# A change to a kernel

A Trainium2 kernel in raw Bass. Each change is traced through the code before it is run; then its result is given, and at the end why.

## The inputs

From the reference program:

~~~python
D_MODEL = 1024
BATCH = 1
SEQ = 128
DEPTH = 1
DEC_BATCH = 1
DEC_SEQ = 512
PAST_LEN = 128
GRID_W = 64
N_HEADS = 6
HEAD_DIM = 64
V_DIM = 2 * HEAD_DIM
ATTN_QK_WIDTH = N_HEADS * 2 * HEAD_DIM
ATTN_V_WIDTH = N_HEADS * V_DIM
N_FOURIER_GROUPS = 4
FOURIER_GROUP_DIM = 64
FOURIER_WIDTH = N_FOURIER_GROUPS * FOURIER_GROUP_DIM
IN_WIDTH = 2 * ATTN_QK_WIDTH + ATTN_V_WIDTH + FOURIER_WIDTH + 2 * D_MODEL
N_EXPERTS = 16
CAPACITY_FACTOR = 2
D_FF = 2816
ROPE_THETA = 10000.0
Q_BLOCK = 128
EPS = 1e-6
SUBLN_EPS = 1e-5
N_MOD = 6
kernel_name = 'hybrid_diffusion_diffattn_fnet_ec'
_drawn_inputs = setup_inputs
def setup_inputs(seed: int = 0) -> dict:
    key = jax.random.key(seed)
    ks = jax.random.split(key, 32)
    f32 = jnp.float32
    nrm = lambda k, shape, s: jax.random.normal(k, shape, f32) * s
    return {
        'x_prompt': nrm(ks[0], (BATCH, SEQ, D_MODEL), 1.0),
        'x_sample': nrm(ks[1], (DEC_BATCH, DEC_SEQ, D_MODEL), 1.0),
        'c': nrm(ks[2], (DEC_BATCH, D_MODEL), 1.0),
        'cache_k': nrm(ks[3], (DEC_BATCH, DEPTH, N_HEADS, PAST_LEN, 2 * HEAD_DIM), 1.0),
        'cache_v': nrm(ks[4], (DEC_BATCH, DEPTH, N_HEADS, PAST_LEN, V_DIM), 1.0),
        'c_ctx': nrm(ks[5], (D_MODEL,), 1.0),
        'w_mod': nrm(ks[6], (DEPTH, D_MODEL, N_MOD * D_MODEL), 0.5 * D_MODEL ** -0.5),
        'b_mod': nrm(ks[7], (DEPTH, N_MOD * D_MODEL), 0.02),
        'g_pre_mix': 1.0 + nrm(ks[8], (DEPTH, D_MODEL), 0.02),
        'g_post_mix': 1.0 + nrm(ks[9], (DEPTH, D_MODEL), 0.02),
        'g_pre_ffn': 1.0 + nrm(ks[10], (DEPTH, D_MODEL), 0.02),
        'g_post_ffn': 1.0 + nrm(ks[11], (DEPTH, D_MODEL), 0.02),
        'w_in': nrm(ks[12], (DEPTH, D_MODEL, IN_WIDTH), D_MODEL ** -0.5),
        'lam_q1': nrm(ks[13], (DEPTH, HEAD_DIM), 0.1),
        'lam_k1': nrm(ks[14], (DEPTH, HEAD_DIM), 0.1),
        'lam_q2': nrm(ks[15], (DEPTH, HEAD_DIM), 0.1),
        'lam_k2': nrm(ks[16], (DEPTH, HEAD_DIM), 0.1),
        'g_subln': 1.0 + nrm(ks[17], (DEPTH, V_DIM), 0.02),
        'w_proj_attn': nrm(ks[18], (DEPTH, ATTN_V_WIDTH, D_MODEL), ATTN_V_WIDTH ** -0.5),
        'w_proj_fourier': nrm(ks[19], (DEPTH, FOURIER_WIDTH, D_MODEL), FOURIER_WIDTH ** -0.5),
        'w_out': nrm(ks[20], (DEPTH, D_MODEL, D_MODEL), D_MODEL ** -0.5),
        'w_router': nrm(ks[21], (DEPTH, D_MODEL, N_EXPERTS), D_MODEL ** -0.5),
        'w_gate': nrm(ks[22], (DEPTH, N_EXPERTS, D_MODEL, D_FF), D_MODEL ** -0.5),
        'w_up': nrm(ks[23], (DEPTH, N_EXPERTS, D_MODEL, D_FF), D_MODEL ** -0.5),
        'w_down': nrm(ks[24], (DEPTH, N_EXPERTS, D_FF, D_MODEL), D_FF ** -0.5),
    }
def setup_inputs(seed=0):
    import zlib
    import numpy as np
    out = dict(_drawn_inputs(seed))
    spreads = {}
    factors = {'g_post_ffn': 8.0, 'lam_k1': 2.902, 'lam_k2': 2.874, 'g_subln': 3.295}
    for name, (base, spread) in spreads.items():
        noise = np.random.default_rng([zlib.crc32(name.encode()), seed]).standard_normal(out[name].shape)
        drawn = base * np.exp(spread * noise) if base else spread * noise
        out[name] = __import__('jax').numpy.asarray(drawn.astype(out[name].dtype))
    for name, factor in factors.items():
        out[name] = (out[name] * factor).astype(out[name].dtype)
    return out
~~~

## The kernel

This version passes the check below. Parts that the changes do not touch are left out, as marked.

~~~python
from contextlib import ExitStack
import math
import numpy as np
import concourse.bass as bass
from concourse import mybir
F32 = mybir.dt.float32
F32R = mybir.dt.float32r
U32 = mybir.dt.uint32
I32 = mybir.dt.int32
ALU = mybir.AluOpType
ACT = mybir.ActivationFunctionType
AXX = mybir.AxisListType.X
P = 128
D = 1024
KD = D // P
LAT = 512
CTX = 128
TOK = LAT + CTX
NT = TOK // P
NL = LAT // P
H = 6
DH = 64
# ... lines 23 to 26 left out
HS = LAT // 2
HC = HS + 1
KEYS = P + LAT + CTX
E_ = 16
# ... lines 31 to 35 left out
CL = 2 * LAT // E_
CC = 2 * CTX // E_
CT = CL + CC
NMOD = 6
# ... lines 40 to 46 left out
RS = 8
PAIRS = 17
CP = 96
# ... lines 50 to 52 left out
def constants():
    tok = np.arange(LAT)
    half = DH // 4
# ... lines 56 to 59 left out
    rope = np.stack([cos.reshape(LAT, DH), sin.reshape(LAT, DH)], 1)
    def dft(n):
        a = 2 * np.pi * (np.outer(np.arange(n), np.arange(n)) % n) / n
        return np.cos(a), np.sin(a)
    def seq(n):
        c, s = dft(n)
        return np.stack([c, s], 1) / math.sqrt(n * FD)
    c, s = dft(FD)
    chan = np.concatenate([np.kron(np.eye(2), c), np.kron(np.eye(2), -s)], 1)
# ... lines 69 to 75 stand in the diff
    parts = [np.eye(P, dtype=np.float32)]
    parts += [col(i[n]) for n in ("b_mod", "g_pre_mix", "g_post_mix", "g_pre_ffn", "g_post_ffn", "c", "c_ctx", "g_subln")]
    return np.concatenate(parts, 1)
def lam_rows(i):
    lam = np.concatenate([np.asarray(i[n])[0] for n in ("lam_q1", "lam_k1", "lam_q2", "lam_k2")])
    return np.tile(lam, (P, 1))
# ... lines 82 to 91 left out
    both = np.stack([np.asarray(w_gate)[0], np.asarray(w_up)[0]]).reshape(2, E_, KD, P, FF)
# ... lines 93 to 118 left out
def condition_rows(i):
    rows = np.concatenate([np.asarray(i["c"]).reshape(-1), np.asarray(i["c_ctx"]).reshape(-1)])
    return np.tile(rows, (P, 1))
def program(nc, a, o):
# ... lines 123 to 125 left out
    with ExitStack() as ctx:
        def at(name, off, shape, dt=F32):
            return nc.alloc_sbuf_tensor_at(name, shape, dt, offset=SB0 + off)
        def sem(name):
            return ctx.enter_context(nc.semaphore(name))
        ps = ctx.enter_context(nc.psum_tensor("ps", [P, 8, 512], F32))
        xn_dram = nc.dram_tensor("xn_dram", [4 * TOK, 256], F32)
        ysum_dram = nc.dram_tensor("ysum_dram", [TOK, D], F32)
        x1_dram = nc.dram_tensor("x1_dram", [2 * TOK, 512], F32)
        gg_dram = nc.dram_tensor("gg_dram", [2 * KD, P], F32)
        RING = 135168
# ... lines 137 to 143 left out
        x1 = at("x1", RING, [P, NT, D])
# ... lines 145 to 160 left out
        dftl = at("dftl", 110592, [P, NL, HC + HS])
        even = at("even", 122848, [P, 2, HC])
        dftc = at("dftc", 124928, [P, 2, CTX])
        chan = at("chan", 125952, [P, 256])
# ... lines 165 to 169 left out
        rope = at("rope", 126976, [P, NL, 2, DH])
# ... lines 171 to 185 left out
        ggrow = at("ggrow", 32768, [P, 2, D])
        row = [at(f"row{i}", o_, [P, D]) for i, o_ in enumerate((118784, 98304))]
# ... lines 188 to 215 left out
        xe = at("xe", E0, [P, 3, 256])
        xs = at("xs", E0 + 47104, [P, 3, 256])
        fG = at("fG", E0 + 11264, [E_, 3, 4, 32])
        yrA, yrB = at("yrA", E0 + 4096, [P, 512]), at("yrB", E0 + 6144, [P, 512])
        xeT = at("xeT", E0 + 8192, [P, KD, CP])
# ... lines 221 to 230 left out
        idxA, idxB = at("idxA", E0 + 51584, [P, E_], I32), at("idxB", E0 + 51648, [CC, 2, E_], I32)
        gA, gB = at("gA", E0 + 51776, [P, E_]), at("gB", E0 + 51840, [P, E_])
        idx_sA = at("idx_sA", E0 + 51904, [P, 1], I32)
# ... lines 234 to 241 stand in the diff
            off = S0[0]
            S0[0] += (int(np.prod(shape[1:])) * 4 + 31) // 32 * 32
            return at(name, off, shape, dt)
        par = small("par", [P, 225])
        ident, pT = par[:, 0:P], par[:, P:P + 97]
        w_r = small("w_r", [P, KD, E_])
        modT = small("modT", [P, NMOD * KD, 2])
        A1, A2 = small("A1", [P, 2, KD]), small("A2", [P, 2, KD])
# ... lines 250 to 253 left out
        ssy, rsy = small("ssy", [P, NT]), small("rsy", [P, NT])
        ss2, rs2 = small("ss2", [P, NT]), small("rs2", [P, NT])
        lsum, lexp, nlam = small("lsum", [P, 2]), small("lexp", [P, 2]), small("nlam", [P, 1])
        lneg, lden, lrec = small("lneg", [P, NT]), small("lden", [P, NT]), small("lrec", [P, NT])
        aff = [small(f"aff{i}", [P, E_]) for i in range(2)]
        work_c = small("work_c", [E_, CTX])
        idxT = small("idxT", [P, 3, E_], I32)
        idx_g = [small(f"idx_g{g}", [P, 1], I32) for g in range(3)]
        assert SB0 + S0[0] <= 229344, S0[0]
        G_PRE_MIX, G_POST_MIX, G_PRE_FFN, G_POST_FFN, C_COL = 48, 56, 64, 72, 80
        SH1, SC1, GT1, SH2, SC2, GT2 = (KD * i for i in range(NMOD))
        ld_par, ld_tab, ld_cache, ld_dft, ld_wo = (
            sem(n) for n in ("ld_par", "ld_tab", "ld_cache", "ld_dft", "ld_wo"))
        ld_x = [sem(f"ld_x{t}") for t in range(NT)]
# ... lines 268 to 294 left out
        gg_done, gg_ev = sem("gg_done"), sem("gg_ev")
        m_hi, m_lo, wo_hi_ready, wo_lo_ready = (sem(n) for n in ("m_hi", "m_lo", "wo_hi_ready", "wo_lo_ready"))
        y_done, y_used, x1_ready, x1_sq, x1_T = (
            sem(n) for n in ("y_done", "y_used", "x1_ready", "x1_sq", "x1_T"))
        h2_a, h2_v, lg_done, lneg_ready, lexp_ready, aff_ready, affT_done, affT_used = (
            sem(n) for n in ("h2_a", "h2_v", "lg_done", "lneg_ready", "lexp_ready", "aff_ready", "affT_done", "affT_used"))
        x2_stored = [sem(f"x2_stored{i}") for i in range(2)]
# ... lines 302 to 305 left out
        tab_ready, tabT_done, tab_set = sem("tab_ready"), sem("tabT_done"), sem("tab_set")
        yb_low, yb_high = sem("yb_low"), sem("yb_high")
        w_ld = [sem(f"w_ld{i}") for i in range(RS)]
# ... lines 309 to 315 stand in the diff
        f_sq, f_ready, out_stored, prompt_stored = (sem(n) for n in ("f_sq", "f_ready", "out_stored", "prompt_stored"))
        ctx_summed, ld_f, ld_half = sem("ctx_summed"), sem("ld_f"), sem("ld_half")
        x1_stored, gg_set, gg_stored, gg_loaded = (sem(n) for n in ("x1_stored", "gg_set", "gg_stored", "gg_loaded"))
# ... lines 319 to 321 left out
        row_rs, f_rs = sem("row_rs"), sem("f_rs")
        p_chain = sem("p_chain")
        v_chain = sem("v_chain")
        x_mul, x_add = sem("x_mul"), sem("x_add")
# ... lines 326 to 337 left out
        UNITS = [("f", 0, c, t) for t in (0, NL) for c in range(2)]
# ... lines 339 to 347 left out
        QK = [u for u, x in enumerate(UNITS) if x[0] in "qk"]
        MOD_AT, MOD_T_AT = {}, {}
        behind, slot = 0, 0
        for kind, i in FLOW[N_M1:]:
            if kind == "in":
                behind, slot = min(u for u, x in enumerate(UNITS) if x[1] == i) + 1, 0
# ... lines 354 to 402 left out
        def half_taken(eng, n):
            m, r = divmod(n, 6)
            eng.wait_ge(*((sig_done, 4 * m + r + 1) if r < 4 else (pf_ev, 2 * m + r - 3)))
        TILES = [NL] + list(range(NL))
        LATE = list(range(NL)) + [NL]
        LAST = [0, 1, 2, 3, NL]
        def mixed_rs(i):
# ... lines 410 to 415 stand in the diff
            return 1 if t == NL else 0
        def slab_multiplied(eng, kind, i):
            if kind == "in":
# ... lines 419 to 421 left out
        def val(e, per, c):
            return e[0] * per + (e[1] * per + c)
# ... lines 424 to 447 left out
        def weights(x):
# ... lines 449 to 451 left out
            m, half = pair_of[x]
# ... lines 453 to 481 left out
        def _(sp):
            sp.dma_start(par[:, :], a["small"]).then_inc(ld_par, 16)
            for t in TILES:
                src = a["x_prompt"][0] if t == NL else a["x_sample"][0, t * P:(t + 1) * P]
# ... lines 486 to 493 left out
            def load_slab(kind, i):
# ... lines 495 to 497 left out
                dst = slab_of(kind, i)
# ... lines 499 to 562 left out
            for t in LATE:
                src = a["x_prompt"][0] if t == NL else a["x_sample"][0, t * P:(t + 1) * P]
                sp.dma_start(x1[:, home(t), :], src).then_inc(ld_x[t], 16)
# ... lines 566 to 570 left out
                n = e % len(LAST_AT)
                sp.dma_start(last_block[n][:, :], w_dn_last[e]).then_inc(w_last_ld[n], 16)
            for n, pair in enumerate(PAIR_W):
# ... lines 574 to 579 stand in the diff
                if n == 6:
                    sp.wait_ge(x2_stored[1], 16 * (NT // 2))
# ... lines 582 to 591 stand in the diff
                    sp.dma_start(gg_l[:, :], rows.to_broadcast([P, D])).then_inc(gg_loaded, 16)
                if n >= RS:
                    sp.wait_ge(w_used, place[PAIR_W[n - RS][1]] + 1)
                dst = ring[n % RS]
                if kind == "d":
                    sp.dma_start(dst[:, :], w_dn[e, (sum(GD[:G]) + k) // 4]).then_inc(w_ld[n % RS], 16)
                elif G < 2:
                    sp.dma_start(dst[:, :], w_gu[e, (KD * G + k) // 2]).then_inc(w_ld[n % RS], 16)
                else:
                    sp.dma_start(dst[:, 0:3072], w_gu_rest[e, k // 2]).then_inc(w_ld[n % RS], 16)
                if n == RS - 1:
                    sp.wait_ge(y_used, NT)
# ... lines 604 to 606 left out
            for i, t in enumerate(LAST):
                sp.wait_ge(f_ready, i + 1)
                dst = y_prompt[0] if t == NL else y_sample[0, t * P:(t + 1) * P]
# ... lines 610 to 616 left out
        def _(pool):
            steps = [0]
            def link(ins):
                steps[0] += 1
                ins.then_inc(p_chain, 1)
                pool.wait_ge(p_chain, steps[0])
# ... lines 623 to 650 left out
            def gather(g, done):
                rows = xn_dram[0:4 * LAT, :] if g < 2 else xn_dram[:, :]
                pool.indirect_dma_start(xe[:, g, :], None, rows,
                                        bass.IndirectOffsetOnAxis(ap=idx_g[g][:, :], axis=0)).then_inc(done, 16)
            def residual_stored(t):
                dst = x1_dram[2 * t * P:2 * (t + 1) * P, :].rearrange("(p n) d -> p (n d)", n=2)
                pool.dma_start(dst, x1[:, home(t), :]).then_inc(x1_stored, 16)
# ... lines 658 to 686 stand in the diff
            def scatter():
                pool.indirect_dma_start(ysum_dram[:, :], bass.IndirectOffsetOnAxis(ap=idx_r[:, :], axis=0), yr[0:CT, :], None,
                                        compute_op=ALU.add).then_inc(scattered, 16)
# ... lines 690 to 696 stand in the diff
            first_rows(1)
            pool.wait_ge(tab_set, 1)
            pool.wait_ge(gg_set, 1)
            pool.dma_start(gg_dram[:, :], ggT[:, :]).then_inc(gg_stored, 16)
            with pool.Fori(0, E_ - 2) as e:
                pool.wait_ge(xs_ready, e + 2)
# ... lines 703 to 709 stand in the diff
                pool.wait_ge(scattered, e * 16 + NT * 16)
                pool.sem_inc(pool_turn, 1)
                pool.tensor_copy(idx_r[:, :], idxR[:, bass.ds(e, 1)]).then_inc(idxs_set, 1)
                pool.wait_ge(idxs_set, e + 1)
                pool.sem_inc(pool_turn, 1)
                pool.wait_ge(yr_ready, e * 2 + 2)
                pool.sem_inc(pool_turn, 1)
# ... lines 717 to 765 left out
        def _(pe):
            def mm(out, lhsT, rhs, first, last, **kw):
                return pe.matmul(out, lhsT, rhs, start=first, stop=last, **kw)
# ... lines 769 to 945 left out
            def gate_piece(n):
                m, j, x, k = PIECES[n]
                half, s = 6 * m + 2 * j + x, 2 * m + j
# ... lines 949 to 989 left out
            for m in range(KD):
# ... lines 991 to 1003 left out
                if m == 0:
# ... lines 1005 to 1007 left out
                    for c in range(2):
                        for k in range(KD):
                            last = pe.transpose(ps[:, 4 + 2 * c + k // 4, (k % 4) * P:(k % 4 + 1) * P],
                                                GG1[:, c, k:k + 1].to_broadcast([P, P]), ident)
                    last.then_inc(gg_done, 1)
            def out_proj(i, s0, s1):
                t = LATE[i]
                if s0 == 0:
                    if i == 0:
# ... lines 1017 to 1029 stand in the diff
                    last = mm(out, hi, wo_lo[:, k, n * 512:(n + 1) * 512], False, k == KD - 1)
                if s1 == 2 * KD:
                    last.then_inc(y_done, 1)
            def x1_T_(i):
                pe.wait_ge(x1_ready, i + 1)
                if i >= 1:
                    pe.wait_ge(h2_a, i)
                    pe.wait_ge(h2_v, i)
                for k in range(KD):
                    last = pe.transpose(ps[:, 4 + k // 4, (k % 4) * P:(k % 4 + 1) * P],
                                        x1[:, home(LATE[i]), k * P:(k + 1) * P], ident)
                last.then_inc(x1_T, 1)
            def router(i):
                pe.wait_ge(h2_a, i + 1)
# ... lines 1044 to 1049 left out
            def aff_T(i):
                t = LATE[i]
                pe.wait_ge(aff_ready, i + 1)
                if t == NL:
                    pe.wait_ge(affT_used, 1)
                dst = ps[0:E_, 7, P:2 * P] if t == NL else ps[0:E_, 7, t * P:(t + 1) * P]
                pe.transpose(dst, aff[i % 2][:, :], ident).then_inc(affT_done, 1)
# ... lines 1057 to 1062 left out
            out_proj(1, 8, 16)
            out_proj(2, 0, 8)
            x1_T_(1)
            out_proj(2, 8, 10)
            router(0)
            out_proj(2, 10, 16)
# ... lines 1069 to 1103 stand in the diff
            def gate_up(e, G):
                n = 2 * GW[G]
                for k in range(KD):
                    if k == 0 and G == 0:
                        pe.wait_ge(x_add, val(e, 2, 3))
                    if k == 0 and G == 2:
                        pe.wait_ge(hid_ready, val(e, NGRP, 1))
                    elif k == 0 and not is_first(e):
                        pe.wait_ge(hid_ready, val(e, NGRP, 0 if G == 0 else -1))
# ... lines 1113 to 1118 left out
            def down(e, G):
                pe.wait_ge(hidT_ready, val(e, NGRP, G + 1))
# ... lines 1121 to 1148 left out
            def first_part(G, ks, groups):
                n = 2 * GW[G]
                for k in ks:
                    w = arrived(("gu", 0, G, k))
                    for g in groups:
                        for x in range(4):
                            last = mm(ps[32 * x:32 * x + 32, group_bank(G) + g, 0:n], xeT[:, k, 32 * g:32 * g + 32],
# ... lines 1156 to 1187 stand in the diff
                    first_gate_up()
                else:
                    gate_up(e, 0)
# ... lines 1191 to 1198 left out
        def _(act):
# ... lines 1200 to 1225 left out
            def modulated(k, c, c0, c1):
                return act.activation(hT[:, k, c0:c1], hT[:, k, c0:c1], ACT.Identity, bias=modT[:, SH1 + k, c:c + 1],
                                      scale=A1[:, c, k:k + 1])
# ... lines 1229 to 1391 left out
            def scale_rows():
# ... lines 1393 to 1395 left out
                for b in range(4):
                    act.activation(ggrow[:, b // 2, (b % 2) * 512:(b % 2 + 1) * 512], ps[:, 4 + b, :],
                                   ACT.Copy).then_inc(gg_ev, 1)
            def merged_high(m):
                act.wait_ge(mg_ev, m + 1)
                act.wait_ge(gate_done, 6 * KD)
                act.activation(mT_hi[:, :, m, :], mT[:, m, :].rearrange("p (t c) -> p t c", c=P), ACT.Copy).then_inc(m_hi, 1)
            def out_high(k):
                act.wait_ge(ld_wo, 16)
                act.activation(wo_hi[:, k, :], wo_sb[:, k, :], ACT.Copy).then_inc(wo_hi_ready, 1)
            for m in range(KD):
# ... lines 1407 to 1410 left out
                    scale_rows()
                if 2 <= m < 6:
                    out_high(2 * m - 4)
# ... lines 1414 to 1420 stand in the diff
                act.wait_ge(x1_ready, i + 1)
                act.activation(row[i % 2][:, :], x1[:, home(LATE[i]), :], ACT.Square,
                               accum_out=ss2[:, i:i + 1]).then_inc(x1_sq, 1)
            def quarters(i):
                act.wait_ge(row_rs, residual_rs(i))
                if i >= 2:
                    act.wait_ge(x2_stored[i % 2], 16 * (i // 2))
                dst = xq[i % 2][:, :].rearrange("p (x f c) -> p f x c", x=4, f=KD)
                src = x1[:, home(LATE[i]), :].rearrange("p (f x c) -> p f x c", f=KD, x=4)
                act.activation(dst, src, ACT.Copy, scale=rs2[:, i:i + 1]).then_inc(xq_ready, 1)
            def h2_high(i):
                act.wait_ge(x1_T, i + 1)
                if i >= 2:
                    act.wait_ge(lg_done, i - 1)
                act.activation(h2T[i % 2][:, 4:KD, :], ps[:, 5, :].rearrange("p (k t) -> p k t", k=4), ACT.Copy).then_inc(h2_a, 1)
            def l_exp(i):
# ... lines 1437 to 1442 stand in the diff
                y_square(i)
                x1_square(i)
                h2_high(i)
# ... lines 1446 to 1449 left out
            l_exp(1)
            x1_square(3)
            l_exp(2)
# ... lines 1453 to 1462 stand in the diff
            l_exp(4)
            def silu(e, G):
                act.wait_ge(w_used, used_up("gu", e, G))
                if G > 0 or not is_first(e):
                    act.wait_ge(hid_ready, val(e, NGRP, G))
                b = group_bank(G)
                act.activation(sil[:, :, 0:GW[G]], ps[:, b:b + 3, 0:GW[G]], ACT.Silu).then_inc(sil_ready, 1)
            def result_out(e):
                act.wait_ge(w_used, used_up("d", e, 2))
                act.wait_ge(scattered, val(e, 16, 16 * NT))
                for n in range(2):
                    last = act.activation(yr[0:CL, 512 * n:512 * n + 512], ps[CL * n:CL * n + CL, 3, :], ACT.Copy,
                                          scale=gA[CL * n:CL * n + CL, bass.ds(number(e), 1)])
                last.then_inc(yr_ready, 1)
                for n in range(2):
                    last = act.activation(yr[CL:CT, 512 * n:512 * n + 512], ps[32 * n:32 * n + CC, 4, :], ACT.Copy,
                                          scale=gB[32 * n:32 * n + CC, bass.ds(number(e), 1)])
# ... lines 1480 to 1518 left out
            act.activation(f_dump[0:64, 512:1024], yrB[0:64, :], ACT.Square, scale=D ** -0.5,
                           accum_out=ssz[0:64, 1:2]).then_inc(f_sq, 1)
# ... lines 1521 to 1523 left out
        def _(dve):
            steps = [0]
            def link(ins):
                steps[0] += 1
                ins.then_inc(v_chain, 1)
                dve.wait_ge(v_chain, steps[0])
# ... lines 1530 to 1782 left out
            for c in range(2):
                dve.tensor_tensor(w_s[:, c, :, :], w_r[:, :, :],
                                  modT[:, SH2:SH2 + KD, c:c + 1].to_broadcast([P, KD, E_]), ALU.mult)
                last = dve.tensor_tensor(w_g[:, c, :, :], w_r[:, :, :],
                                         A2[:, c, :].unsqueeze(2).to_broadcast([P, KD, E_]), ALU.mult)
            link(last)
            for c in range(2):
                last = dve.tensor_reduce(s_part[:, c, :], w_s[:, c, :, :].rearrange("p k e -> p e k"), AXX, ALU.add)
# ... lines 1791 to 1797 stand in the diff
                dve.wait_ge(row_rs, mixed_rs(i))
                dve.scalar_tensor_tensor(row[i % 2][:, :], ps[:, b:b + 2, :].rearrange("p b n -> p (b n)"),
                                         rsy[:, i:i + 1], ggrow[:, cond(t), :], ALU.mult, ALU.mult).then_inc(y_used, 1)
                dve.wait_ge(y_used, i + 1)
                dve.tensor_tensor(x1[:, home(t), :], x1[:, home(t), :], row[i % 2][:, :], ALU.add).then_inc(x1_ready, 1)
            def h2_low(i):
                dve.wait_ge(x1_T, i + 1)
                if i >= 2:
                    dve.wait_ge(lg_done, i - 1)
                dve.tensor_copy(h2T[i % 2][:, 0:4, :], ps[:, 4, :].rearrange("p (k t) -> p k t", k=4)).then_inc(h2_v, 1)
            def l_max(i):
                c = cond(LATE[i])
                dve.wait_ge(lg_done, i + 1)
                dve.wait_ge(row_rs, residual_rs(i))
                link(dve.scalar_tensor_tensor(lg[i % 2][:, :], ps[:, 6, 0:E_], rs2[:, i:i + 1], s_row[:, c, :], ALU.mult, ALU.add))
                dve.tensor_reduce(lneg[:, i:i + 1], lg[i % 2][:, :], AXX, ALU.max, negate=True).then_inc(lneg_ready, 1)
            def affinity(i):
                dve.wait_ge(lexp_ready, i + 1)
# ... lines 1816 to 1821 stand in the diff
                link(dve.max_index(i8, v8, work[:, 0:n]))
                if more:
                    link(dve.match_replace(work[:, 0:n], v8, work[:, 0:n], -1.0))
            residual(0)
            h2_low(0)
            dve.wait_ge(shift_done, 1)
            link(dve.tensor_copy(s_row[:, :, :], ps[:, 6, 64:64 + 2 * E_].rearrange("p (c e) -> p c e", c=2)))
            residual(1)
            h2_low(1)
            l_max(0)
            affinity(0)
# ... lines 1833 to 1845 stand in the diff
            def scaled(c, g0, g1):
                src = xs[:, g0:g1, :].rearrange("p g (f j) -> p f g j", f=KD)
                dst = xeT[:, :, 32 * g0:32 * g1].rearrange("p f (g j) -> p f g j", j=32)
                gain_ = A2[:, c, :].unsqueeze(2).unsqueeze(3).to_broadcast([P, KD, g1 - g0, 32])
                dve.tensor_tensor(dst, src, gain_, ALU.mult).then_inc(x_mul, 1)
            def shifted(c, g0, g1):
# ... lines 1852 to 1890 stand in the diff
            link(dve.tensor_copy(work_c[:, :], ps[0:E_, 7, P:2 * P]))
            for r in range(CC // 8):
                choose(work_c, CTX, CL, r, r < CC // 8 - 1)
            for x in range(4):
                for n in range(2):
                    last = dve.tensor_scalar(fG[:, 2, x, CC * n:CC * (n + 1)], topi[:, CL:CT], 4.0, float(4 * LAT + x),
# ... lines 1897 to 1907 stand in the diff
            for n in range(2):
                dve.tensor_scalar(fA[:, n * CL:(n + 1) * CL], topf[:, 0:CL], 2.0, float(n), ALU.mult, ALU.add)
                dve.tensor_scalar(fB[:, n, :], topf[:, CL:CT], 2.0, float(n), ALU.mult, ALU.add)
                dve.tensor_copy(vA[:, n * CL:(n + 1) * CL], topv[:, 0:CL])
            for n in range(4):
# ... lines 1913 to 1919 stand in the diff
                dve.tensor_scalar(idx_oB[n][:, :], ps[0:CC, 4, (5 + n) * E_ - 1:(5 + n) * E_], -2.0 * LAT, None, ALU.add)
            dve.tensor_copy(ggT[:, :], ps[0:2 * KD, 4, 256:256 + P]).then_inc(gg_set, 1)
# ... lines 1922 to 1940 stand in the diff
                dve.wait_ge(sil_ready, val(e, NGRP, G + 1))
                if G > 0 or not is_first(e):
                    dve.wait_ge(hidT_ready, val(e, NGRP, G))
                n, b = GW[G], group_bank(G)
                dve.tensor_tensor(hid[:, :, 0:n], sil[:, :, 0:n], ps[:, b:b + 3, n:2 * n], ALU.mult).then_inc(hid_ready, 1)
            def turned(e, G):
                dve.wait_ge(hid_ready, val(e, NGRP, G + 1))
                dve.transpose(hidT[G][:, :, :], hid[:, :, 0:GW[G]]).then_inc(hidT_ready, 1)
            def result_sum(e):
                dve.wait_ge(w_used, used_up("d", e, 2))
                dve.tensor_copy(yb[CL:CT, :], ps[CL + 32:CT + 32, 4, :]).then_inc(yb_high, 1)
                dve.wait_ge(yb_high, val(e, 1, 1))
                dve.wait_ge(yb_low, val(e, 1, 1))
                scale = gB[CL:CT, bass.ds(number(e), 1)]
                dve.scalar_tensor_tensor(yr[CL:CT, 0:512], ps[CL:CT, 4, :], scale, yr[CL:CT, 0:512], ALU.mult, ALU.add)
                dve.scalar_tensor_tensor(yr[CL:CT, 512:D], yb[CL:CT, :], scale, yr[CL:CT, 512:D],
                                         ALU.mult, ALU.add).then_inc(yr_ready, 1)
# ... lines 1958 to 2060 left out
~~~

## The check

Each version is built for the chip and then run in the instruction-level simulator with its race detector on. The run must end, and the outputs must be finite and agree with the reference within bounds. A version can fail by a data race, a semaphore race, a deadlock, NaN or inf, wrong values, a read of memory that it has not written, or a refusal by the build. The simulator fills memory that was never written with NaN and refuses most reads of bytes that still belong to an earlier tile. The race detector takes semaphore waits and drains, with what follows from them, as order. Queue order serves between TensorE's matmuls and transposes, except in the row-tile case below; on another engine it does not order a compute instruction's write after an earlier compute instruction's read, whatever the distance. It also counts as data races, when nothing orders them, two engines on one PSUM bank and 32-partition quadrant, reads included; two matmuls from different row tiles of one tiling mode into one bank and quadrant; and two Pool instructions in which different Q7 cores both read or both write the same 16 partitions, the cores being counted from each operand's start partition. A wait on an engine's compute instruction covers its earlier compute instructions. Most reads of SBUF or PSUM bytes last written under another tensor's name are refused, padding included.

## Change 1, to the kernel above

~~~diff
--- before.py
+++ after.py
@@ -69,7 +69,9 @@
     rope = rope.reshape(NL, P, 2 * DH).transpose(1, 0, 2)
     long = seq(LAT)
     half = np.concatenate([long[:, 0, 0:HC], long[:, 1, 0:HS]], 1).reshape(NL, P, HC + HS).transpose(1, 0, 2)
-    return {"rope": rope, "dftl": half, "dftc": seq(CTX), "chan": chan}
+    earlier = np.arange(P)[None, :] < np.arange(P)[:, None]
+    order = np.concatenate([np.tile(np.arange(CL), (P, 1)), earlier], 1)
+    return {"rope": rope, "dftl": half, "dftc": seq(CTX), "chan": chan, "order": order}
 def small_columns(i):
     def col(v):
         return np.asarray(v, dtype=np.float32).reshape(-1, P).T
@@ -234,8 +236,15 @@
         idx_r, idxR = at("idx_r", E0 + 52032, [CT, 1], I32), at("idxR", E0 + 52064, [CT, E_], I32)
         idx_sB = [at(f"idx_sB{n}", E0 + 51936 + 32 * n, [CC, 1], I32) for n in range(2)]
         work = at("work", 131072, [E_, LAT])
-        topv = at("topv", 117120, [E_, CT])
-        topi = at("topi", 117440, [E_, CT], U32)
+        topv = at("topv", 133120, [E_, CT])
+        topi = at("topi", 133440, [E_, CT], U32)
+        order = at("order", 106496, [P, CL + P])
+        places, earlier = order[:, 0:CL], order[:, CL:CL + P]
+        a0, rank = at("a0", 107264, [P, NL]), at("rank", 107296, [P, NL])
+        counts5 = at("counts5", 107328, [P, NL, 5])
+        onehot = at("onehot", 107424, [P, NL, CL])
+        chosen = at("chosen", 108448, [P, 512])
+        compared = at("compared", 108448, [P, 20 * P], mybir.dt.bfloat16)
         topf = at("topf", E0 + 49792, [E_, CT])
         S0 = [E0 + 53248]
         def small(name, shape, dt=F32):
@@ -309,7 +318,9 @@
         w_last_ld = [sem(f"w_last_ld{i}") for i in range(len(LAST_AT))]
         idxg_set, idxs_set, gathered, scattered = (
             sem(n) for n in ("idxg_set", "idxs_set", "gathered", "scattered"))
-        first_gathered, first_turned, y_scaled = sem("first_gathered"), sem("first_turned"), sem("y_scaled")
+        ld_order, a0_ready, a0_spread, counted, onehot_ready = (
+            sem(n) for n in ("ld_order", "a0_ready", "a0_spread", "counted", "onehot_ready"))
+        first_chosen, chosen_copied, first_T = sem("first_chosen"), sem("chosen_copied"), sem("first_T")
         pool_turn = sem("pool_turn")
         xs_ready, sil_ready, hid_ready, yr_ready = (
             sem(n) for n in ("xs_ready", "sil_ready", "hid_ready", "yr_ready"))
@@ -410,6 +421,8 @@
             return NT + 2 * i + 1
         def residual_rs(i):
             return NT + 2 * i + 2
+        def y_bank(i):
+            return 3 if LATE[i] == NL else 2 * (i % 2)
         def home(t):
             return t if t == NL else NL - 1 - t
         def cond(t):
@@ -574,6 +587,7 @@
                 kind, e, G, k = pair[0]
                 if n == 2:
                     sp.wait_ge(mg_ev, KD)
+                    sp.dma_start(order[:, :], a["order"]).then_inc(ld_order, 16)
                     sp.wait_ge(y_done, 4)
                 if n == 3:
                     sp.wait_ge(y_done, NT)
@@ -582,10 +596,10 @@
                     sp.wait_ge(x1_sq, NL)
                     sp.wait_ge(lg_done, NL)
                 if n == RS - 1:
-                    sp.wait_ge(tabT_done, 4)
+                    sp.wait_ge(first_T, 1)
                     sp.wait_ge(x1_sq, NT)
                     sp.wait_ge(x2_stored[0], 16 * ((NT + 1) // 2))
-                    sp.wait_ge(lg_done, NT)
+                    sp.wait_ge(lexp_ready, NT)
                 if n == 4 * PAIRS:
                     sp.wait_ge(gg_stored, 16)
                     rows = gg_dram[0:KD, :].rearrange("(o k) p -> o (k p)", o=1)
@@ -658,29 +672,16 @@
             for i, t in enumerate(LATE):
                 pool.wait_ge(row_sq, NT + i + 1)
                 rstd(rsy[:, i:i + 1], ssy[:, i:i + 1], D, EPS).then_inc(row_rs, 1)
-                if t == NL:
-                    for x in range(2):
-                        pool.wait_ge(x2_stored[x], 32)
-                    pool.wait_ge(idxg_set, 1)
-                    gather(0, first_gathered)
-                    pool.wait_ge(gg_ev, 4)
-                    pool.wait_ge(y_scaled, 1)
-                    pool.tensor_tensor(row[0][:, :], row[0][:, :], ggrow[:, 1, :], ALU.mult).then_inc(y_used, 1)
-                    pool.wait_ge(ld_x[NL], 32)
-                    pool.wait_ge(y_used, NT)
-                    pool.tensor_tensor(x1[:, home(NL), :], x1[:, home(NL), :], row[0][:, :], ALU.add).then_inc(x1_ready, 1)
                 pool.wait_ge(x1_sq, i + 1)
                 rstd(rs2[:, i:i + 1], ss2[:, i:i + 1], D, EPS).then_inc(row_rs, 1)
-                if t == NL:
-                    pool.wait_ge(idxg_set, 2)
-                    gather(1, first_gathered)
                 pool.wait_ge(xq_ready, i + 1)
                 dst = xn_dram[4 * t * P:4 * (t + 1) * P, :].rearrange("(p x) d -> p (x d)", x=4)
                 pool.dma_start(dst, xq[i % 2][:, :]).then_inc(x2_stored[i % 2], 16)
                 if t < NL:
                     residual_stored(t)
             pool.wait_ge(x2_stored[0], 16 * ((NT + 1) // 2))
-            pool.wait_ge(idxg_set, 3)
+            pool.wait_ge(x2_stored[1], 16 * (NT // 2))
+            pool.wait_ge(idxg_set, 1)
             gather(2, gathered)
             residual_stored(NL)
             pool.wait_ge(tab_set, 1)
@@ -690,7 +691,7 @@
             def first_rows(e):
                 for g in range(3):
                     pool.tensor_copy(idx_g[g][:, :], idxT[:, g, e:e + 1]).then_inc(idxg_set, 1)
-                pool.wait_ge(idxg_set, 3 * e + 3)
+                pool.wait_ge(idxg_set, 3 * e + 1)
                 for g in range(3):
                     gather(g, gathered)
             pool.wait_ge(xs_ready, 1)
@@ -703,7 +704,7 @@
                 pool.sem_inc(pool_turn, 1)
                 for g in range(3):
                     pool.tensor_copy(idx_g[g][:, :], idxT[:, g, bass.ds(e + 2, 1)]).then_inc(idxg_set, 1)
-                pool.wait_ge(idxg_set, e * 3 + 9)
+                pool.wait_ge(idxg_set, e * 3 + 7)
                 pool.sem_inc(pool_turn, 1)
                 for g in range(3):
                     gather(g, gathered)
@@ -1017,13 +1018,13 @@
                         pe.wait_ge(gg_ev, 4)
                         pe.wait_ge(mg_ev, KD - 1)
                     if i >= 2:
-                        pe.wait_ge(y_used, i - 1)
+                        pe.wait_ge(y_used, i if t == NL else i - 1)
                 for s in range(s0, s1):
                     n, k = divmod(s, KD)
                     if i == 0 and n == 0:
                         pe.wait_ge(m_lo, k + 1)
                         pe.wait_ge(wo_lo_ready, k + 1)
-                    out = ps[:, 2 * (i % 2) + n, :]
+                    out = ps[:, y_bank(i) + n, :]
                     hi, lo = mT_hi[:, t, k, :], mT_lo[:, k, t * P:(t + 1) * P]
                     mm(out, hi, wo_hi[:, k, n * 512:(n + 1) * 512], k == 0, False)
                     mm(out, lo, wo_hi[:, k, n * 512:(n + 1) * 512], False, False)
@@ -1069,35 +1070,55 @@
             out_proj(3, 0, 8)
             x1_T_(2)
             out_proj(3, 8, 16)
+            def a0_rows(t):
+                if t == 0:
+                    pe.wait_ge(y_used, NL)
+                pe.wait_ge(a0_ready, t + 1)
+                pe.transpose(ps[:, 2, t * P:(t + 1) * P], a0[:, t:t + 1].to_broadcast([P, P]), ident).then_inc(a0_spread, 1)
+            def choose_first():
+                pe.wait_ge(onehot_ready, 1)
+                for t in range(NL):
+                    for x in range(4):
+                        half, g = divmod(x, 2)
+                        last = mm(ps[32 * x:32 * x + 32, 1, :], onehot[:, t, 32 * g:32 * g + 32],
+                                  x1[:, home(t), 512 * half:512 * half + 512], t == 0, t == NL - 1)
+                last.then_inc(first_chosen, 1)
+            def first_turn():
+                pe.wait_ge(chosen_copied, 1)
+                for c in range(4):
+                    last = pe.transpose(ps[:, 2, c * P:(c + 1) * P], chosen[:, c * P:(c + 1) * P], ident)
+                last.then_inc(first_T, 1)
             router(1)
             aff_T(0)
-            out_proj(4, 0, 1)
             router(2)
-            out_proj(4, 1, 2)
             x1_T_(3)
-            out_proj(4, 2, 3)
+            a0_rows(0)
+            a0_rows(1)
+            out_proj(4, 0, 2)
             aff_T(1)
+            a0_rows(2)
             router(3)
-            out_proj(4, 3, 5)
+            out_proj(4, 2, 5)
             aff_T(2)
+            a0_rows(3)
             aff_T(3)
-            out_proj(4, 5, 16)
+            out_proj(4, 5, 8)
+            choose_first()
+            out_proj(4, 8, 11)
+            first_turn()
+            out_proj(4, 11, 16)
             def rows_T(bank_, g):
                 return pe.transpose(ps[:, bank_, g * E_:(g + 1) * E_], fG[:, g, :, :].rearrange("e x j -> e (x j)"),
                                     par[0:E_, 0:E_])
             def tables_T():
                 pe.transpose(ps[0:2 * KD, 4, 256:256 + P], GG2[:, :, :].rearrange("p c k -> p (c k)"), ident)
-                pe.wait_ge(tab_ready, 4)
+                pe.wait_ge(tab_ready, 3)
                 pe.transpose(ps[:, 4, 0:E_], fA[:, :], par[0:E_, 0:E_])
                 for n in range(2):
                     pe.transpose(ps[0:CC, 4, (4 + n) * E_:(5 + n) * E_], fB[:, n, :], par[0:E_, 0:E_])
                 pe.transpose(ps[:, 4, 2 * E_:3 * E_], vA[:, :], par[0:E_, 0:E_])
                 pe.transpose(ps[0:CT, 4, 6 * E_:7 * E_], topf[:, :], par[0:E_, 0:E_])
                 pe.transpose(ps[:, 4, 3 * E_:4 * E_], vB[:, :], par[0:E_, 0:E_]).then_inc(tabT_done, 1)
-            pe.wait_ge(affT_used, 1)
-            pe.wait_ge(tab_ready, 1)
-            rows_T(7, 0).then_inc(tabT_done, 1)
-            x1_T_(NT - 1)
             def arrived(x):
                 wait_weights(pe, x)
                 return weights(x)
@@ -1156,32 +1177,33 @@
                                       w[:, x * n:(x + 1) * n], k == 0, k == KD - 1)
                     if 2 in groups:
                         last.then_inc(w_used, 1)
-            def second_rows():
+            def context_rows():
+                pe.wait_ge(tab_ready, 1)
+                rows_T(3, 2).then_inc(tabT_done, 1)
+            def latent_rows():
                 pe.wait_ge(tab_ready, 2)
-                rows_T(7, 1).then_inc(tabT_done, 1)
-            def context_rows():
-                pe.wait_ge(tab_ready, 3)
-                rows_T(3, 2).then_inc(tabT_done, 1)
+                for g in range(2):
+                    last = rows_T(7, g)
+                last.then_inc(tabT_done, 1)
             def first_gate_up():
-                pe.wait_ge(x_add, 1)
-                first_part(0, range(1), (0,))
-                second_rows()
-                first_part(0, range(1, 3), (0,))
+                pe.wait_ge(x_add, 2)
+                first_part(0, range(3), (0, 1))
+                x1_T_(NT - 1)
+                first_part(0, range(3, 4), (0, 1))
                 router(NT - 1)
-                first_part(0, range(3, 7), (0,))
+                first_part(0, range(4, 5), (0, 1))
                 aff_T(NT - 1)
-                first_part(0, range(7, KD), (0,))
-                first_part(1, range(2), (0,))
+                first_part(0, range(5, 7), (0, 1))
                 context_rows()
-                first_part(1, range(2, 4), (0,))
-                pe.wait_ge(x_add, 2)
-                first_part(0, range(4), (1,))
-                tables_T()
-                first_part(0, range(4, KD), (1,))
+                first_part(0, range(7, KD), (0, 1))
+                first_part(1, range(3), (0, 1))
+                latent_rows()
+                first_part(1, range(3, 4), (0, 1))
                 pe.wait_ge(x_add, 3)
                 first_part(0, range(KD), (2,))
+                tables_T()
                 for k in range(KD):
-                    first_part(1, (k,), (1, 2) if k < 4 else (0, 1, 2))
+                    first_part(1, (k,), (2,) if k < 4 else (0, 1, 2))
                 pe.wait_ge(tab_set, 1)
             def multiply_expert(e):
                 if is_first(e):
@@ -1414,7 +1436,7 @@
                     out_high(2 * m - 3)
             def y_square(i):
                 act.wait_ge(y_done, i + 1)
-                b = 2 * (i % 2)
+                b = y_bank(i)
                 act.activation(row[i % 2][:, :], ps[:, b:b + 2, :].rearrange("p b n -> p (b n)"), ACT.Square, scale=0.5,
                                accum_out=ssy[:, i:i + 1]).then_inc(row_sq, 1)
             def x1_square(i):
@@ -1437,6 +1459,7 @@
                 act.wait_ge(lneg_ready, i + 1)
                 if i >= 2:
                     act.wait_ge(affT_done, i - 1)
+                    act.wait_ge(a0_ready, i - 1)
                 act.activation(aff[i % 2][:, :], lg[i % 2][:, :], ACT.Exp, bias=lneg[:, i:i + 1],
                                accum_out=lden[:, i:i + 1]).then_inc(lexp_ready, 1)
             for i in range(NL - 1):
@@ -1453,10 +1476,14 @@
             h2_high(3)
             quarters(3)
             l_exp(3)
+            act.wait_ge(first_chosen, 1)
+            act.activation(chosen[:, :], ps[:, 1, :], ACT.Copy).then_inc(chosen_copied, 1)
+            act.wait_ge(first_T, 1)
+            for c in range(4):
+                last = act.activation(xeT[:, 4 + c, 0:CL], ps[:, 2, c * P + CL:(c + 1) * P], ACT.Identity,
+                                      bias=modT[:, SH2 + 4 + c, 0:1], scale=A2[:, 0, 4 + c:5 + c])
+            last.then_inc(x_add, 1)
             y_square(4)
-            act.wait_ge(row_rs, mixed_rs(NT - 1))
-            act.activation(row[0][:, :], ps[:, 0:2, :].rearrange("p b n -> p (b n)"), ACT.Copy,
-                           scale=rsy[:, 4:5]).then_inc(y_scaled, 1)
             x1_square(4)
             h2_high(4)
             quarters(4)
@@ -1791,7 +1818,7 @@
             last.then_inc(wr_ready, 1)
             def residual(i):
                 t = LATE[i]
-                b = 2 * (i % 2)
+                b = y_bank(i)
                 if i == 0:
                     dve.wait_ge(gg_ev, 4)
                 dve.wait_ge(ld_x[t], 32)
@@ -1816,6 +1843,9 @@
                 link(dve.reciprocal(lrec[:, i:i + 1], lden[:, i:i + 1]))
                 dve.tensor_scalar(aff[i % 2][:, :], aff[i % 2][:, :], lrec[:, i:i + 1], None,
                                   ALU.mult).then_inc(aff_ready, 1)
+                if i < NL:
+                    dve.wait_ge(aff_ready, i + 1)
+                    dve.tensor_copy(a0[:, i:i + 1], aff[i % 2][:, 0:1]).then_inc(a0_ready, 1)
             def choose(work, n, c0, r, more):
                 v8, i8 = topv[:, c0 + 8 * r:c0 + 8 * r + 8], topi[:, c0 + 8 * r:c0 + 8 * r + 8]
                 link(dve.max(v8, work[:, 0:n]))
@@ -1833,13 +1863,49 @@
             residual(2)
             h2_low(2)
             l_max(1)
+            dumped = [0]
+            def compare(t, n0, n1, slot, op, within=None):
+                out = compared[:, dumped[0]:dumped[0] + (n1 - n0) * P]
+                dumped[0] += (n1 - n0) * P
+                there = ps[:, 2, n0 * P:n1 * P]
+                if within is None:
+                    done = dve.tensor_scalar(out, there, a0[:, t:t + 1], None, op, ALU.add,
+                                             accum_out=counts5[:, t, slot:slot + 1])
+                else:
+                    done = dve.scalar_tensor_tensor(out, there, a0[:, t:t + 1], within, op, ALU.mult,
+                                                    accum_out=counts5[:, t, slot:slot + 1])
+                return done
             residual(3)
             affinity(1)
             l_max(2)
             h2_low(3)
             affinity(2)
+            link(dve.memset(counts5[:, :, :], 0.0))
+            dve.wait_ge(ld_order, 16)
+            dve.wait_ge(a0_spread, 2)
+            compare(0, 0, 2, 0, ALU.is_gt)
+            compare(0, 0, 1, 3, ALU.is_equal, earlier)
+            compare(1, 0, 1, 4, ALU.is_ge)
+            compare(1, 1, 2, 0, ALU.is_gt)
+            compare(1, 1, 2, 3, ALU.is_equal, earlier)
             l_max(3)
+            dve.wait_ge(a0_spread, 3)
+            compare(0, 2, 3, 1, ALU.is_gt)
+            compare(1, 2, 3, 1, ALU.is_gt)
+            compare(2, 0, 2, 4, ALU.is_ge)
+            compare(2, 2, 3, 1, ALU.is_gt)
+            compare(2, 2, 3, 3, ALU.is_equal, earlier)
             affinity(3)
+            dve.wait_ge(a0_spread, 4)
+            for t in range(NL):
+                compare(t, 3, 4, 2, ALU.is_gt)
+            compare(3, 0, 3, 4, ALU.is_ge)
+            link(compare(3, 3, 4, 3, ALU.is_equal, earlier))
+            dve.tensor_reduce(rank[:, :], counts5[:, :, :], AXX, ALU.add).then_inc(counted, 1)
+            dve.wait_ge(counted, 1)
+            for t in range(NL):
+                last = dve.tensor_scalar(onehot[:, t, :], places, rank[:, t:t + 1], rs2[:, t:t + 1], ALU.is_equal, ALU.mult)
+            last.then_inc(onehot_ready, 1)
             dve.wait_ge(affT_done, NL)
             dve.tensor_copy(work[:, :], ps[0:E_, 7, :]).then_inc(affT_used, 1)
             dve.wait_ge(affT_used, 1)
@@ -1852,39 +1918,27 @@
                 dst = xeT[:, :, 32 * g0:32 * g1]
                 shift = modT[:, SH2:SH2 + KD, c:c + 1].to_broadcast([P, KD, 32 * (g1 - g0)])
                 dve.tensor_tensor(dst, dst, shift, ALU.add).then_inc(x_add, 1)
-            def first_tokens(g):
-                c = g // 2
-                src, dst = xe[:, g, :], xs[:, g, :]
-                dve.transpose(dst, src).then_inc(xs_ready if c else first_turned, 1)
-                dve.wait_ge(*((xs_ready, 1) if c else (first_turned, g + 1)))
-                scaled(c, g, g + 1)
-                dve.wait_ge(x_mul, g + 1)
-                shifted(c, g, g + 1)
-            def row_list(g):
-                for x in range(4):
-                    last = dve.tensor_scalar(fG[:, g, x, :], topi[:, 32 * g:32 * g + 32], 4.0, float(x), ALU.mult, ALU.add)
-                link(last)
-                dve.sem_inc(tab_ready, 1)
-            def first_index(g):
-                dve.wait_ge(tabT_done, g + 1)
-                dve.tensor_copy(idx_g[g][:, :], ps[:, 7, g * E_:g * E_ + 1]).then_inc(idxg_set, 1)
-            for r in range(4):
+            def first_latents():
+                dve.wait_ge(first_T, 1)
+                for c in range(4):
+                    last = dve.tensor_scalar(xeT[:, c, 0:CL], ps[:, 2, c * P:c * P + CL], A2[:, 0, c:c + 1],
+                                             modT[:, SH2 + c, 0:1], ALU.mult, ALU.add)
+                last.then_inc(x_add, 1)
+            def first_context():
+                dve.wait_ge(gathered, 16)
+                dve.transpose(xs[:, 2, :], xe[:, 2, :]).then_inc(xs_ready, 1)
+                dve.wait_ge(xs_ready, 1)
+                scaled(1, 2, 3)
+                dve.wait_ge(x_mul, 1)
+                shifted(1, 2, 3)
+            for r in range(3):
                 choose(work, LAT, 0, r, True)
-            dve.wait_ge(y_done, NT)
-            row_list(0)
-            v8, i8 = topv[:, 32:40], topi[:, 32:40]
-            link(dve.max(v8, work[:, :]))
-            first_index(0)
-            link(dve.max_index(i8, v8, work[:, :]))
-            link(dve.match_replace(work[:, :], v8, work[:, :], -1.0))
-            for r in range(5, CL // 8):
-                choose(work, LAT, 0, r, r < CL // 8 - 1)
-            dve.wait_ge(first_gathered, 16)
-            first_tokens(0)
-            row_list(1)
+            first_latents()
+            for r in range(3, 5):
+                choose(work, LAT, 0, r, True)
+            residual(NT - 1)
             h2_low(NT - 1)
-            first_index(1)
-            dve.tensor_copy(idxT[:, 0:2, :], ps[:, 7, 0:2 * E_].rearrange("p (g e) -> p g e", g=2))
+            choose(work, LAT, 0, 5, True)
             l_max(NT - 1)
             affinity(NT - 1)
             dve.wait_ge(affT_done, NT)
@@ -1897,11 +1951,19 @@
                                              ALU.mult, ALU.add)
             link(last)
             dve.sem_inc(tab_ready, 1)
-            dve.wait_ge(tabT_done, 3)
+            dve.wait_ge(tabT_done, 1)
             dve.tensor_copy(idx_g[2][:, :], ps[:, 3, 2 * E_:2 * E_ + 1]).then_inc(idxg_set, 1)
             dve.tensor_copy(idxT[:, 2, :], ps[:, 3, 2 * E_:3 * E_])
-            dve.wait_ge(first_gathered, 32)
-            first_tokens(1)
+            for r in range(6, CL // 8):
+                choose(work, LAT, 0, r, r < CL // 8 - 1)
+            for g in range(2):
+                for x in range(4):
+                    last = dve.tensor_scalar(fG[:, g, x, :], topi[:, 32 * g:32 * g + 32], 4.0, float(x), ALU.mult, ALU.add)
+            link(last)
+            dve.sem_inc(tab_ready, 1)
+            dve.wait_ge(tabT_done, 2)
+            dve.tensor_copy(idxT[:, 0:2, :], ps[:, 7, 0:2 * E_].rearrange("p (g e) -> p g e", g=2))
+            first_context()
             dve.tensor_copy(topf[:, 0:CL], topi[:, 0:CL])
             link(dve.tensor_scalar(topf[:, CL:CT], topi[:, CL:CT], float(LAT), None, ALU.add))
             link(dve.memset(vB[:, :], 0.0))
@@ -1913,7 +1975,7 @@
                 last = dve.tensor_copy(vB[:, 32 * n:32 * n + CC], topv[:, CL:CT])
             link(last)
             dve.sem_inc(tab_ready, 1)
-            dve.wait_ge(tabT_done, 4)
+            dve.wait_ge(tabT_done, 3)
             dve.tensor_copy(idxA[:, :], ps[:, 4, 0:E_])
             dve.tensor_copy(idxB[:, :, :], ps[0:CC, 4, 4 * E_:6 * E_].rearrange("p (n e) -> p n e", n=2))
             for n in range(2):
@@ -1922,19 +1984,16 @@
             dve.tensor_copy(gA[:, :], ps[:, 4, 2 * E_:3 * E_])
             dve.tensor_copy(idxR[:, :], ps[0:CT, 4, 6 * E_:7 * E_])
             dve.tensor_copy(gB[:, :], ps[:, 4, 3 * E_:4 * E_]).then_inc(tab_set, 1)
-            dve.wait_ge(tab_set, 1)
-            dve.wait_ge(gathered, 16)
-            first_tokens(2)
             def tokens_scaled(e):
                 dve.wait_ge(gathered, val(e, 48, 16))
-                dve.wait_ge(x_mul, val(e, 2, 1))
+                dve.wait_ge(x_mul, val(e, 2, -1))
                 dve.transpose(xs[:, :, :].rearrange("p g d -> p (g d)"), xe[:, :, :].rearrange("p g d -> p (g d)")).then_inc(
                     xs_ready, 1)
                 dve.wait_ge(xs_ready, val(e, 1, 1))
                 scaled(0, 0, 2)
                 scaled(1, 2, 3)
             def tokens_shifted(e):
-                dve.wait_ge(x_mul, val(e, 2, 3))
+                dve.wait_ge(x_mul, val(e, 2, 1))
                 shifted(0, 0, 2)
                 shifted(1, 2, 3)
             def gated(e, G):
~~~

### Trace

1. Hunks in order.
- `constants`: new table `order`, [P, CL+P] = [128,192].
- SBUF: `topv`/`topi` move to 133120/133440; new `order` 106496, `a0` 107264, `rank` 107296, `counts5` 107328, `onehot` 107424, `chosen` and `compared` both at 108448.
- Semaphores: three dropped, eight added.
- `y_bank`: the context tile goes to banks 3,4.
- SP: loads `order`; slot 7 waits on `first_T` and `lexp_ready`.
- Pool: context residual and first gathers removed; `idxg_set` counts fall by 2.
- PE: `out_proj` waits and banks; `a0_rows` (bank 2), `choose_first` (bank 1), `first_turn` (bank 2); `tab_ready` and `tabT_done` renumbered; `first_gate_up` reordered.
- ACT: `y_bank`, `a0_ready` wait, `chosen` copy, `xeT` chunks 4-7 from bank 2.
- DVE: `a0` copy, `compare`, `rank`, `onehot`, `first_latents`, `first_context`, `residual(4)`, `x_mul` counts.

2. Layout of the new tensors. `order` is 768 B and ends at 107264. `counts5` is 80 B and ends at 107408. `onehot` is 1024 B and ends at 108448. `chosen` ends at 110496. The `compare` widths in blocks are 2+1+1+1+1, 1+1+2+1+1, 4+3+1, which total 20, so `compared` is filled exactly: 5120 B, ending at 113568. `work` ends at 131072+2048 = 133120, where `topv` begins; `topi` ends at 133760, below RING. Other occupants of 106496-113568 are in lines left out. `compared` is never read. `chosen` is written over it after `first_chosen`, which follows `onehot_ready`, which follows every compare; `first_turn` reads it under its own name after `chosen_copied`.

3. Bank 2, `a0_rows` against `compare`. `a0_rows(0)` waits `y_used >= 4`, so `residual(3)` has released banks 2,3. DVE waits `a0_spread >= 2` and runs five compares on columns 0:256 of bank 2, over all quadrants. PE meanwhile reaches `a0_rows(2)`, which writes `ps[:, 2, 256:384]` behind `pe.wait_ge(a0_ready, 3)`. The third `a0_ready` increment comes from `affinity(2)`, which stands before `link(dve.memset(counts5...))` and before the five compares.

4. Do PE's earlier waits hold `a0_rows(2)` behind those compares? Between `a0_rows(1)` and `a0_rows(2)` stand two calls:
- `out_proj(4, 0, 2)` waits `y_used >= 4`, from `residual(3)`.
- `aff_T(1)` waits `aff_ready >= 2`, from `affinity(1)`.

Both producers precede the compares on DVE. In the other direction the compares wait only for `a0_spread >= 2`, which is the transpose of t=1; the wait for 3 comes after `l_max(3)`. The printed lines therefore leave a TensorE write and VectorE reads of bank 2 unordered. The Trainium skill, "PSUM — Partial Sum Buffer", states that two engines on one bank and quadrant collide even at disjoint columns, and the detector counts this on any schedule. This is a data race.

5. `a0_rows(3)` waits `a0_ready >= 4` from `affinity(3)`, which follows the second group of compares on DVE; a wait covers that engine's earlier instructions. The third group waits `a0_spread >= 4`. `first_turn` rewrites bank 2 after `chosen_copied`, which descends from `onehot_ready`. These accesses are ordered.

6. Bank 2 after `first_turn`. ACT waits `first_T >= 1` and reads `ps[:, 2, c*P+64:(c+1)*P]`. DVE in `first_latents` waits the same `first_T >= 1` and reads `ps[:, 2, c*P:c*P+64]`. ACT's last wait on DVE before that is `lneg_ready` and `a0_ready` in `l_exp(3)`, both earlier than `first_latents`. DVE between `affT_done` and `first_latents` waits only on PE and on its own chain. Two readers of one bank and quadrant with no order between them: a second race, later in the program.

7. Banks 3,4 for the context tile. `out_proj(4, 0, 2)` writes bank 3 after `y_used >= 4`. Bank 4 is first written at s=8, in `out_proj(4, 8, 11)`, after `choose_first` waits `onehot_ready`; that covers `h2_low(3)`, the DVE read of bank 4. `x1_T_(4)` overwrites banks 4,5 after `x1_ready >= 5`, incremented inside `residual(4)` after its read. ACT's `y_square(4)` read precedes DVE's through `row_sq`, Pool's `rstd` and `row_rs`. `first_part(0, ...)` uses `group_bank`, whose definition is left out. `context_rows` writes bank 3 after `tab_ready >= 1`, which DVE raises after `residual(4)`, so that write is ordered.

8. Bank 1 in `choose_first`. The last reader is `residual(2)` on DVE, covered by `onehot_ready`. Shapes: lhsT [128,32], rhs [128,512], output 32 partitions by 512, four column tiles in separate quadrants, each started at t=0. `x1` tiles 0-3 are written by DVE before `onehot_ready`. The operands are legal for TensorE.

9. Counts.
- `idxg_set`: DVE gives 1; `first_rows(1)` gives 4 = 3·1+1; loop trip 0 gives 7, trip 13 gives 46 = 13·3+7.
- `x_mul`: `first_context` gives 1. Expert 1 waits `val(e,2,-1)` = 1, adds two, and `tokens_shifted` waits 3. Expert 15 waits 29, then 31.
- `x_add`: ACT and DVE give one each, PE waits 2 for both; `shifted(1,2,3)` gives 3, and it depends on `tabT_done`, which PE raises after that wait.
- `tab_ready` 1,2,3 and `tabT_done` 1,2,3 pair up as context rows, latent rows and tables.
- `gathered`: 16 after `gather(2)`, then 64 for expert 1, which equals `val(e,48,16)`.

None of these disagree.

10. Deadlock cycles. DVE's `a0_spread >= 2` needs `a0_ready >= 2` and `x1_T_(3)`, both fed by earlier DVE work. `l_max(3)` needs `router(3)`, which follows `a0_rows(2)` and needs `h2_low(3)`, already issued. `residual(4)` needs `y_done = 5`, behind `first_turn`, which needs ACT's copy after `l_exp(3)`; all of these resolve. `first_context` needs `gathered`, which needs `idxg_set` and `quarters(4)`, both earlier. No cycle appears.

11. `aff` and `a0`. The copy waits `aff_ready >= i+1` on its own engine. ACT's rewrite of `aff[i % 2]` waits `a0_ready >= i-1`, at most 3 for i=4, which is reachable. `counts5` is zeroed and linked before use, and the (t, slot) pairs written are all distinct.

12. Removed waits. `pe.wait_ge(affT_used, 1)` before the bank 7 rows is gone; `latent_rows` waits `tab_ready >= 2`, which follows DVE's reads of bank 7. The Pool waits on `x2_stored[1]` are restored before `gather(2)`. Whether the builder accepts the `accum_out` forms with a bf16 output cannot be decided from the printed lines; the Trainium skill does not say.

13. Weighing. Counts, space and wait cycles close. Two bank conflicts follow from printed lines and hold on every schedule for a detector that goes by waits. The first met is `a0_rows(2)` writing bank 2 against the five compares gated only by `a0_spread >= 2`; the second is ACT against DVE on bank 2 after `first_T`. A refusal by the build is possible but not shown. The forecast is a data race on PSUM bank 2.

Verdict before the run: it fails with a data race (chance of passing: 4 in 100).

### Result

The version failed with a data race.

~~~text
PsumBankConflict: PSUM bank conflict (core 0): DVE READ(ps) and the earlier PE WRITE(ps) both use PSUM bank 2, partitions 0-31, and nothing orders them: the earlier instruction is PE instruction #2708 and engine DVE is only synchronized with PE instructions through #2700.
Prior Instruction I-4430 :  PE Matmult wait:S[a0_ready]>=3 out=[dt.float32@ps_set+1280:[[4096, 128], [1, 128]]] in=[dt.float32@par_232_set:[[225, 128], [1, 128]], dt.float32@a0_225_set+2:[[4, 128], [0, 128]]] start_tensor_calc=True stop_tensor_calc=True is_transpose=True tile_size=(128, 128) tile_position=(0, 0)  update:S[a0_spread]++1
Current Instruction I-13987 : DVE TensorScalarPtr wait:S[a0_spread]>=2 out=[dt.bfloat16@compared_230_set:[[2560, 128], [1, 256]], dt.float32@counts5_227_set:[[20, 128], [1, 1]]] in=[dt.float32@ps_set+1024:[[4096, 128], [1, 256]], dt.float32@a0_225_set:[[4, 128], [1, 1]]] op0=AluOpType.is_gt reverse0=False op1=AluOpType.add reverse1=False apply_transpose=False is_tensor_scalar_addr=False is_scalar_tensor_tensor=False is_tensor_tensor_scan=False negate_second_output=False 
~~~

## Trying a fix

Steps 3 and 4 found this: PE #2708, under `a0_ready >= 3`, is `a0_rows(2)`; the DVE compare waits only `a0_spread >= 2`, hence PE #2700. Waiting for 3 before the first group orders both directions. Step 6's unordered ACT and DVE reads of bank 2 need ordering too, through `x_add`.

~~~diff
--- before.py
+++ after.py
@@ -1883,5 +1883,5 @@
             link(dve.memset(counts5[:, :, :], 0.0))
             dve.wait_ge(ld_order, 16)
-            dve.wait_ge(a0_spread, 2)
+            dve.wait_ge(a0_spread, 3)
             compare(0, 0, 2, 0, ALU.is_gt)
             compare(0, 0, 1, 3, ALU.is_equal, earlier)
@@ -1921,4 +1921,5 @@
             def first_latents():
                 dve.wait_ge(first_T, 1)
+                dve.wait_ge(x_add, 1)
                 for c in range(4):
                     last = dve.tensor_scalar(xeT[:, c, 0:CL], ps[:, 2, c * P:c * P + CL], A2[:, 0, c:c + 1],
~~~

The compares start after the third transpose, and the fourth needs `affinity(3)`, behind two groups of them. The third transpose needs only `affinity(2)` and earlier DVE work, so no cycle forms. ACT raises `x_add` to 1 without needing `first_latents`, and DVE's later increments follow its wait. Space and final counts stay as they were. The remaining risk is overlap with buffers in left-out lines, or a later conflict that the first stop hid. Chance of passing: 77 in 100.

The patched version passed the check.

The pass confirms that waiting for the third transpose orders `a0_rows(2)` and the first compares, with the rest of the change kept. The `x_add` wait was not run alone. Overlap is given up at both places. The third transpose also stands behind `x1_T_(3)`, which waits for ACT through `h2_a`; no cycle comes of that, since on ACT `h2_high(2)` precedes `l_exp(2)`, which `affinity(2)` needs. The patched version was not run on a chip.

## Why change 1 failed

The rule comes from the message and from the Trainium skill, "PSUM — Partial Sum Buffer": two engines on one bank and quadrant need order, even at disjoint columns, two readers included. Before the change, in the printed lines of this stretch, PE filled bank 2 through `out_proj`: ACT's `y_square` waited for `y_done`, DVE's `residual` for `row_rs`, which follows ACT's read through `row_sq` and Pool's `rstd`, and the refill at i=3 waited `y_used >= 2`. Earlier uses of the bank are in lines left out. The same page states that an overlap in time raises `PSUM_COLLISION` and mostly gives readers wrong data (not run).

The trace in hindsight. Steps 3 and 4 decided it. One sentence of step 2 is false: not every other occupant of 106496-113568 is in lines left out, since the printed `dftl` starts at 110592 and `compared`, ending at 113568, lies over its first 2976 bytes; the patched version keeps this overlap and passes, so it was not the fault.

The doubt in step 12 about `accum_out` with a bf16 output is settled: the build accepted it, and the reported compare has that form. The second race of step 6 was not reported, as the run stopped earlier; in the patched version DVE waits for ACT's reads through `x_add`. Step 2 (the remaining occupants of 106496-113568 and the last reads of `dftl`), step 7 (`group_bank`, `rstd`) and the expert counts of step 9 rested on left-out lines; the patched version keeps those offsets and counts.

To carry over. When TensorE fills one PSUM bank in stages and another engine starts reading after a partial semaphore count, check that each later write to that bank and quadrant is ordered with those reads, before or after them, or goes to another bank or quadrant. Disjoint columns give no protection, nor do they for two reading engines released by one semaphore.
